# A change to a kernel

A Trainium2 kernel in Tile for eight cores. Each change is traced through the code before it is run; then its result is given, and at the end why.

## The inputs

From the reference program:

~~~python
D_MODEL = 1024
BATCH = 1
SEQ = 1024
DEPTH = 1
GRID_W = 64
CTX_LEN = 256
CHUNK = 64
EPS = 1e-6
NEG_BIG = -1e30
ML_HEADS = 4
ML_QK = D_MODEL // 8
ML_V = D_MODEL // 4
GLA_HEADS = 4
GLA_QK = D_MODEL // 8
GLA_V = D_MODEL // 4
GLA_RANK = 16
GLA_TAU = 16.0
CONV_K = 3
N_GROUPS = 4
EXPERTS_PER_GROUP = 4
N_EXPERTS = N_GROUPS * EXPERTS_PER_GROUP
TOP_K = 2
D_EXPERT = D_MODEL // 2
MOE_BLOCK = 128
ML_QK_W = ML_HEADS * ML_QK
ML_V_W = ML_HEADS * ML_V
GLA_QK_W = GLA_HEADS * GLA_QK
GLA_V_W = GLA_HEADS * GLA_V
IN_SIZES = (ML_QK_W, ML_QK_W, ML_V_W, ML_V_W, 4 * ML_HEADS,
            GLA_QK_W, GLA_QK_W, GLA_V_W, GLA_V_W, 2 * GLA_RANK,
            D_MODEL, D_MODEL)
IN_WIDTH = sum(IN_SIZES)
kernel_name = 'hybrid_mlstm_gla_hmoe_dit'
_drawn_inputs = setup_float32
def setup_float32(seed: int = 0) -> dict:
    key = jax.random.key(0)
    ks = jax.random.split(key, 26)
    def nrm(k, shape, scale):
        return jax.random.normal(k, shape, jnp.float32) * scale
    L = DEPTH
    d = D_MODEL
    inv = d ** -0.5
    gate_offset = jnp.array([0.0, 3.0], jnp.float32)[None, None, :, None]
    return {
        'x': nrm(ks[0], (BATCH, SEQ, d), 1.0),
        'c': nrm(ks[1], (BATCH, d), 1.0),
        'ctx': nrm(ks[2], (BATCH, CTX_LEN, d), 1.0),
        'c_ctx': nrm(ks[3], (d,), 1.0),
        'w_mod': nrm(ks[4], (L, d, 6 * d), 0.5 * inv),
        'b_mod': nrm(ks[5], (L, 6 * d), 0.01),
        'g_norm1': 1.0 + nrm(ks[6], (L, d), 0.1),
        'w_in': nrm(ks[7], (L, d, IN_WIDTH), inv),
        'ml_conv': nrm(ks[8], (L, CONV_K, CONV_K, 2 * ML_QK_W), 1.0 / CONV_K),
        'ml_conv_b': nrm(ks[9], (L, 2 * ML_QK_W), 0.01),
        'b_mgate': (nrm(ks[10], (L, 2, 2, ML_HEADS), 0.1) + gate_offset).reshape(L, 4 * ML_HEADS),
        'ml_norm': 1.0 + nrm(ks[11], (L, ML_V_W), 0.1),
        'gla_w2': nrm(ks[12], (L, 2, GLA_RANK, GLA_QK_W), GLA_RANK ** -0.5),
        'gla_b2': nrm(ks[13], (L, 2, GLA_QK_W), 0.01),
        'gla_norm': 1.0 + nrm(ks[14], (L, GLA_V_W), 0.1),
        'w_proj_m': nrm(ks[15], (L, ML_V_W, d), ML_V_W ** -0.5),
        'w_proj_g': nrm(ks[16], (L, GLA_V_W, d), GLA_V_W ** -0.5),
        'w_out': nrm(ks[17], (L, d, d), inv),
        'g_norm2': 1.0 + nrm(ks[18], (L, d), 0.1),
        'w_grp': nrm(ks[19], (L, d, N_GROUPS), inv),
        'b_grp': nrm(ks[20], (L, N_GROUPS), 0.01),
        'w_rexp': nrm(ks[21], (L, d, N_EXPERTS), inv),
        'b_rexp': nrm(ks[22], (L, N_EXPERTS), 0.01),
        'w_up': nrm(ks[23], (L, N_EXPERTS, d, 2 * D_EXPERT), inv),
        'w_down': nrm(ks[24], (L, N_EXPERTS, D_EXPERT, d), D_EXPERT ** -0.5),
        'g_final': 1.0 + nrm(ks[25], (d,), 0.1),
    }
def setup_float32(seed=0):
    import zlib
    import numpy as np
    out = dict(_drawn_inputs(seed))
    spreads = {}
    factors = {'ctx': 4.483,
     'c_ctx': 6.714,
     'b_mod': 4.567,
     'ml_conv_b': 23.532,
     'ml_norm': 4.913,
     'gla_w2': 2.827,
     'gla_b2': 27.295,
     'gla_norm': 4.153,
     'b_grp': 36.402,
     'b_rexp': 33.886}
    for name, (base, spread) in spreads.items():
        noise = np.random.default_rng([zlib.crc32(name.encode()), seed]).standard_normal(out[name].shape)
        drawn = base * np.exp(spread * noise) if base else spread * noise
        out[name] = __import__('jax').numpy.asarray(drawn.astype(out[name].dtype))
    for name, factor in factors.items():
        out[name] = (out[name] * factor).astype(out[name].dtype)
    return out
def setup_inputs():
    return {k: jnp.asarray(v).astype(jnp.bfloat16) for k, v in setup_float32(0).items()}
~~~

## The kernel

This version passes the check below. Parts that the changes do not touch are left out, as marked.

~~~python
import math
import concourse.bass as bass
from concourse import mybir
from concourse.kernels.custom_comms.mesh import tile_mesh_allgather_device, tile_mesh_alltoall_device, tile_mesh_reducescatter_device
F32 = mybir.dt.float32
BF = mybir.dt.bfloat16
ACT = mybir.ActivationFunctionType
ALU = mybir.AluOpType
AX = mybir.AxisListType
ds = bass.ds
GROUPS = [list(range(8))]
EPS = 1e-6
QSCALE = 128.0 ** -0.5
NEG = -1e30
def input_shard_spec():
    return {}
def kernel(tc, ins, outs):
    nc = tc.nc
    V, S, G, T, Y = nc.vector, nc.scalar, nc.gpsimd, nc.tensor, nc.sync
# ... lines 20 to 24 left out
    def dbg(name, ap):
        hook = globals().get("DBG")
        if hook is not None:
            hook(nc, name, ap)
    def bc(ap, n):
        return ap.unsqueeze(ap.ndim if hasattr(ap, "ndim") else len(ap.shape)).to_broadcast(list(ap.shape) + [n])
    from contextlib import ExitStack
    with ExitStack() as es:
# ... lines 33 to 39 left out
        def pa(shape, dt=F32):
            return psA.tile(shape, dt, name="pa")
        def pb(shape, dt=F32):
            return psB.tile(shape, dt, name="pb")
# ... lines 44 to 57 left out
        S.dma_start(out=xc[:], in_=ins["ctx"][0][ds(pid * 32, 32), :])
# ... lines 59 to 61 left out
        S.dma_start(out=rows[16:24, :], in_=ins["g_norm1"][0, :].rearrange("(k p) -> k p", p=128))
        cb = ins["ml_conv_b"][0, :].rearrange("(j n) -> j n", j=2)
        cw = ins["ml_conv"][0].rearrange("a b n -> (a b) n")
        G.dma_start(out=rows[30:32, :], in_=cb[:, ds(hd * 128, 128)])
        G.dma_start(out=rows[32:41, :], in_=cw[:, ds(hd * 128, 128)])
        G.dma_start(out=rows[41:50, :], in_=cw[:, ds(hd * 128 + 512, 128)])
        G.dma_start(out=rows[50:52, :], in_=ins["gla_b2"][0][:, ds(hd * 128, 128)])
# ... lines 69 to 74 left out
        bg = big.tile([128, 1], BF, name="bg")
        V.memset(bg[:], 0.0)
        for r, off in enumerate([0, 8, 4, 12]):
            Y.dma_start(out=bg[32 * r:32 * r + 1, :], in_=ins["b_mgate"][:, ds(hd + off, 1)])
# ... lines 79 to 98 left out
        def late_loads():
            S.copy(out=wout[0:1, 0, 0:1], in_=vsb[0:1, 4, 0:1])
# ... lines 101 to 105 left out
            Y.dma_start(out=br[:, 0:4], in_=ins["b_grp"][0:1, :].to_broadcast([128, 4]))
            Y.dma_start(out=br[:, 4:20], in_=ins["b_rexp"][0:1, :].to_broadcast([128, 16]))
            Y.dma_start(out=g2b[:], in_=ins["g_norm2"][0:1, :].to_broadcast([128, 1024]))
            Y.dma_start(out=gfb[:], in_=ins["g_final"][:].unsqueeze(0).to_broadcast([128, 1024]))
            Y.dma_start(out=ydram[:, :].rearrange("(p c) (a d) -> p (c a) d", p=128, d=256), in_=zrow[:].unsqueeze(1).to_broadcast([128, 32, 256]))
            for g_ in range(4):
                Y.dma_start(out=wdn[:, g_, :, :], in_=dn_src[g_, ds(jx, 1), ds(hf, 1), :, :, :].squeeze(1).squeeze(0))
        onesf = cst.tile([128, 128], F32, name="onesf")
        G.memset(onesf[:], 1.0)
        idf = cst.tile([128, 128], F32, name="idf")
        G.affine_select(out=idf[:], in_=onesf[:], pattern=[[1, 128]], compare_op=ALU.is_equal, fill=0.0, base=0, channel_multiplier=-1)
        idb = cst.tile([128, 128], BF, name="idb")
        V.tensor_copy(out=idb[:], in_=idf[:])
# ... lines 119 to 123 left out
        G.affine_select(out=utri[:], in_=oneb[:], pattern=[[1, 128]], compare_op=ALU.is_gt, fill=0.0, base=0, channel_multiplier=-1)
# ... lines 125 to 136 left out
        pcols = pb([128, 64], BF)
        T.transpose(pcols[:, 0:52], rows[:, :], idb[0:52, 0:52])
        cols = cst.tile([128, 64], F32, name="cols")
        V.tensor_copy(out=cols[:, 0:52], in_=pcols[:, 0:52])
        cth = cst.tile([128, 16], F32, name="cth")
        S.activation(out=cth[:], in_=cols[:, 0:16], func=ACT.Tanh, scale=0.5)
        V.scalar_tensor_tensor(out=cth[:], in0=cth[:], scalar=1.0, in1=cols[:, 0:16], op0=ALU.add, op1=ALU.mult)
        cs = cst.tile([128, 2, 8], BF, name="cs")
        V.tensor_scalar(out=cs[:].rearrange("p a b -> p (a b)"), in0=cth[:], scalar1=0.5, scalar2=None, op0=ALU.mult)
# ... lines 146 to 150 left out
        V.scalar_tensor_tensor(out=xn[:], in0=xo[:], scalar=1.0, in1=xo[:], op0=ALU.mult, op1=ALU.mult, accum_out=ss[:, 0:1])
        V.scalar_tensor_tensor(out=cn[:], in0=xc[:], scalar=1.0, in1=xc[:], op0=ALU.mult, op1=ALU.mult, accum_out=ss[0:32, 1:2])
# ... lines 153 to 156 left out
        pt = pa([128, 8, 128], BF)
        for k in range(8):
            T.transpose(pt[:, k, :], xn[:, k * 128:(k + 1) * 128], idb[:])
        V.tensor_copy(out=hsend[:, :, 0:128], in_=pt[:])
        pt = pa([128, 8, 32], BF)
        for k in range(8):
            T.transpose(pt[:, k, :], cn[:, k * 128:(k + 1) * 128], idb[0:32, 0:32])
        V.tensor_copy(out=hsend[:, :, 128:160], in_=pt[:])
        hT0 = early.tile([128, 8, 8, 160], BF, name="hT0")
        tile_mesh_allgather_device(tc, hT0[:].rearrange("p r k t -> p r (k t)"), hsend[:].rearrange("p k t -> p (k t)"), "R p f -> S p R f", replica_groups=GROUPS, stream="h")
        def mod_part(p, nv):
            pm = pb([128, 2, 2])
# ... lines 169 to 174 left out
        pm = mod_part(0, 2)
        V.tensor_tensor(out=mine1[:], in0=pm[:], in1=bc(cols[:, 24:26], 2), op=ALU.add)
        tile_mesh_allgather_device(tc, ev1[:], mine1[:].rearrange("p a b -> p (a b)"), "R p f -> S p R f", replica_groups=GROUPS, stream="m")
        sh1 = cst.tile([128, 2, 8], F32, name="sh1")
        A1 = cst.tile([128, 2, 8], F32, name="A1")
        for v in range(2):
            V.tensor_copy(out=sh1[:, v, :].rearrange("p (r b) -> p r b", b=2), in_=ev1[:, 0:4, :].rearrange("p r (b v) -> p r b v", v=2)[:, :, :, v])
            V.scalar_tensor_tensor(out=A1[:, v, :].rearrange("p (r b) -> p r b", b=2), in0=ev1[:, 4:8, :].rearrange("p r (b v) -> p r b v", v=2)[:, :, :, v],
                                   scalar=1.0, in1=cols[:, 16:24].rearrange("p (r b) -> p r b", b=2), op0=ALU.add, op1=ALU.mult)
        hT = hw.tile([128, 8, 1280], BF, name="hT")
# ... lines 185 to 194 stand in the diff
        load_W2()
        SEG = [(0, 256), (256, 512), (768, 512)]
        vsb = big.tile([128, 10, 260], BF, name="vsb")
        G.memset(vsb[:, :, 256:260], 1.0)
        gate = big.tile([128, 8, 256], BF, name="gate")
        pay = big.tile([128, 8, 512], BF, name="pay")
        hss = cst.tile([128, 2, 8], F32, name="hss")
        es1.close()
        def proj_T(lhs, si):
            s0, sn = SEG[si]
            pt = pa([128, 512])
            for k in range(8):
                l = lhs(k)
                T.matmul(pt[0:l.shape[-1], 0:sn], lhsT=l, rhs=hT[:, k, s0:s0 + sn], start=(k == 0), stop=(k == 7))
            return pt
        def proj_vo(c):
            pt = pa([128, 512])
            n = 256 if c < 2 else 512
            for k in range(8):
                T.matmul(pt[:, 0:n], lhsT=hT[:, k, c * 128:(c + 1) * 128], rhs=W[:, k, 256:256 + n], start=(k == 0), stop=(k == 7))
            S.copy(out=vsb[:, c, 0:256], in_=pt[:, 0:256])
            return pt
        def proj_mg(c):
            pt = pa([128, 512])
            for k in range(8):
                T.matmul(pt[:, 0:256], lhsT=hT[:, k, (c + 2) * 128:(c + 3) * 128], rhs=W[:, k, 800:1056], start=(k == 0), stop=(k == 7))
            S.activation(out=pay[:, c, 256:512], in_=pt[:, 0:256], func=ACT.Tanh, scale=0.5)
        wpm = hT[:].rearrange("p k t -> p (k t)")[:, 0:8192].rearrange("p (k n) -> p k n", n=1024)
        wpg = W[:].rearrange("p k t -> p (k t)")[:, 0:8192].rearrange("p (k n) -> p k n", n=1024)
# ... lines 224 to 240 stand in the diff
            with ar as ar, aw as aw:
                nrm = ar.tile([128, 256], BF, name="nrm")
                Y.dma_start(out=nrm[:], in_=ins["ml_norm"][0:1, ds(hd * 256, 256)].to_broadcast([128, 256]))
                for r, off in enumerate([0, 8, 4, 12]):
                    V.tensor_copy(out=wx[:, :, 32 * r:32 * r + 1], in_=W[:, :, ds(hd + 768 + off, 1)])
                nrh = ar.tile([128, 256], BF, name="nrh")
                V.tensor_scalar(out=nrh[:], in0=nrm[:], scalar1=0.5, scalar2=None, op0=ALU.mult)
                qkx = [qkp[:, j, 0:1188].rearrange("p (r c) -> p r c", c=66) for j in range(2)]
                qkc = qkp[:, 1, 1188:1446]
                dgs = ar.tile([128, 18, 128], BF, name="dgs")
                for i in range(18):
                    V.tensor_scalar(out=dgs[:, i, :], in0=idb[:], scalar1=cols[:, 32 + i:33 + i], scalar2=None, op0=ALU.mult)
# ... lines 253 to 267 stand in the diff
                        r0 = 1 + 8 * (si - 1)
# ... lines 269 to 278 stand in the diff
                        if si == 0 and j == 0:
                            continue
                        pt = pa([128, 512])
                        if si == 0:
                            for dx in range(3):
                                T.matmul(pt[:, 0:256], lhsT=dgs[:, j * 9 + 3 + dx, :], rhs=qkc[:, dx:dx + 256], start=(dx == 0), stop=(dx == 2))
                        else:
                            r0 = 8 * (si - 1)
                            for dy in range(3):
                                for dx in range(3):
                                    i = dy * 3 + dx
                                    T.matmul(pt[:].rearrange("p (r c) -> p r c", c=64), lhsT=dgs[:, j * 9 + i, :], rhs=qkx[j][:, r0 + dy:r0 + dy + 8, dx:dx + 64], start=(i == 0), stop=(i == 8))
                        S.activation(out=qk[:, j, s0:s0 + sn], in_=pt[:, 0:sn], func=ACT.Silu, bias=cols[:, 30 + j:31 + j])
                for c in range(10):
                    pt = proj_vo(c)
                    if c == 4:
                        late_loads()
                    if c >= 2:
# ... lines 297 to 336 stand in the diff
                ends = ar.tile([128, 2, 10], F32, name="ends")
                prev = ar.tile([128, 2, 10], F32, name="prev")
                dec = ar.tile([128, 2, 10], F32, name="dec")
                D = ar.tile([128, 2, 8, 128], BF, name="D")
                wq = ar.tile([128, 2, 8, 128], BF, name="wq")
                for d in range(2):
                    r = 32 * d
                    e = 127 if d == 0 else 0
# ... lines 345 to 351 stand in the diff
                        V.tensor_copy(out=prev[:, 0, 1:10], in_=ends[:, 0, 0:9])
                        V.tensor_copy(out=prev[:, 0, 0:1], in_=ends[:, 0, 0:1])
                    else:
                        V.tensor_copy(out=prev[:, 1, 0:9], in_=ends[:, 1, 1:10])
                        V.tensor_copy(out=prev[:, 1, 9:10], in_=ends[:, 1, 0:1])
                        V.tensor_copy(out=prev[:, 1, 1:2], in_=ends[:, 1, 1:2])
                    V.tensor_tensor(out=dec[:, d, :], in0=prev[:, d, :], in1=ends[:, d, :], op=ALU.subtract)
                    for hf in range(2):
                        ps3 = pts[1 + hf][:].rearrange("p (c t) -> p c t", t=128)
                        aD = aw.tile([128, 4, 128], F32, name="aD")
                        V.tensor_tensor(out=aD[:], in0=bc(colt["g"][:, d, 2 + 4 * hf:6 + 4 * hf], 128), in1=ps3, op=ALU.subtract)
                        sg_ = 1 if d == 0 else -1
                        G.affine_select(out=aD[:], in_=aD[:], pattern=[[0, 4], [sg_, 128]], compare_op=ALU.is_ge, fill=NEG, base=0, channel_multiplier=-sg_)
                        S.activation(out=D[:, d, 4 * hf:4 * hf + 4, :], in_=aD[:], func=ACT.Exp)
                        aW = aw.tile([128, 4, 128], F32, name="aW")
                        V.tensor_tensor(out=aW[:], in0=bc(prev[:, d, 2 + 4 * hf:6 + 4 * hf], 128), in1=ps3, op=ALU.subtract)
                        S.activation(out=wq[:, d, 4 * hf:4 * hf + 4, :], in_=aW[:], func=ACT.Exp, bias=lnq[:])
                S.activation(out=dec[:], in_=dec[:], func=ACT.Exp)
                dbg("ml_qk", qk[:])
                kw = ar.tile([128, 2, 10, 128], BF, name="kw")
                for (c0, cn) in ((0, 2), (2, 8)):
                    pt = pb([128, 8, 128], BF)
                    for c in range(cn):
                        T.transpose(pt[:, c, :], qk[:, 1, (c0 + c) * 128:(c0 + c + 1) * 128], idb[:])
                    for d in range(2):
                        V.tensor_tensor(out=kw[:, d, c0:c0 + cn, :], in0=pt[:, 0:cn, :], in1=bc(colt["wu"][:, d, c0:c0 + cn], 128), op=ALU.mult)
                qw = ar.tile([128, 2, 8, 128], BF, name="qw")
                for d in range(2):
                    V.tensor_tensor(out=qw[:, d, :, :], in0=qk[:, 0, 256:1280].rearrange("p (c t) -> p c t", t=128), in1=wq[:, d, :, :], op=ALU.mult)
# ... lines 381 to 383 left out
                for i in range(9):
                    for d in range(2):
                        j, nx = orders[d][i], orders[d][i + 1]
                        pt = pc([128, 257])
                        T.matmul(pt[:], lhsT=kw[:, d, j, :], rhs=vsb[:, j, 0:257], start=True, stop=True)
                        if i == 0:
                            V.tensor_copy(out=Cs[:, d, :], in_=pt[:])
                        else:
                            V.scalar_tensor_tensor(out=Cs[:, d, :], in0=Cs[:, d, :], scalar=dec[:, d, j:j + 1], in1=pt[:], op0=ALU.mult, op1=ALU.add)
                        if nx >= 2:
                            S.copy(out=Cb[:, d, nx - 2, :], in_=Cs[:, d, :])
# ... lines 395 to 420 stand in the diff
            with ar as ar, aw as aw:
                nrm = ar.tile([128, 256], BF, name="gnrm")
                Y.dma_start(out=nrm[:], in_=ins["gla_norm"][0:1, ds(hd * 256, 256)].to_broadcast([128, 256]))
                w2p = ar.tile([32, 2, 128], BF, name="w2p")
                G.memset(w2p[:], 0.0)
                for d in range(2):
                    Y.dma_start(out=w2p[16 * d:16 * d + 16, d, :], in_=ins["gla_w2"][0, d][:, ds(hd * 128, 128)])
                lrT = ar.tile([32, 1280], BF, name="lrT")
                for si, (s0, sn) in enumerate(SEG):
                    pt = proj_T(lambda k: W[:, k, 768:800], si)
                    S.copy(out=lrT[:, s0:s0 + sn], in_=pt[0:32, 0:sn])
# ... lines 432 to 461 left out
                for d in range(2):
                    mn = aw.tile([128, 1280], F32, name="mn", tag="f", bufs=4)
                    ab = aw.tile([128, 1280], F32, name="ab", tag="f", bufs=4)
                    mns.append(mn)
                    abs_.append(ab)
                    for (s0, sn) in SEG:
                        pt = pa([128, 512])
                        T.matmul(pt[:, 0:sn], lhsT=w2p[:, d, :], rhs=lrT[:, s0:s0 + sn], start=True, stop=True)
                        S.activation(out=ab[:, s0:s0 + sn], in_=pt[:, 0:sn], func=ACT.Abs, bias=cols[:, 50 + d:51 + d])
                        V.tensor_scalar(out=mn[:, s0:s0 + sn], in0=pt[:, 0:sn], scalar1=cols[:, 50 + d:51 + d], scalar2=0.0, op0=ALU.add, op1=ALU.min)
                    S.activation(out=ab[:], in_=ab[:], func=ACT.Exp, scale=-1.0)
                for d in range(2):
                    S.activation(out=abs_[d][:], in_=abs_[d][:], func=ACT.Ln, bias=1.0)
                for si in (1, 2):
                    pt = proj_T(lambda k: W[:, k, 0:128], si)
                    S.activation(out=qs[:, 4 * si - 4:4 * si, :], in_=pt[:].rearrange("p (c t) -> p c t", t=128), func=ACT.Copy, scale=QSCALE)
                for si, (s0, sn) in enumerate(SEG):
                    pt = proj_T(lambda k: W[:, k, 128:256], si)
                    S.copy(out=ks[:, s0 // 128:(s0 + sn) // 128, :], in_=pt[:, 0:sn].rearrange("p (c t) -> p c t", t=128))
                for c in range(10):
# ... lines 482 to 484 left out
                    if c >= 2:
                        tg = aw.tile([128, 256], BF, name="gtg")
                        S.activation(out=tg[:], in_=pt[:, 256:512], func=ACT.Tanh, scale=0.5)
                        V.scalar_tensor_tensor(out=tg[:], in0=tg[:], scalar=1.0, in1=pt[:, 256:512], op0=ALU.add, op1=ALU.mult)
                        G.tensor_tensor(out=gate[:, c - 2, :], in0=tg[:], in1=nrh[:], op=ALU.mult)
                for d in range(2):
                    mn, ab = mns[d], abs_[d]
                    V.tensor_tensor(out=mn[:], in0=mn[:], in1=ab[:], op=ALU.subtract)
                    for (s0, sn) in SEG:
                        rm = rmask[:, d, 0:sn // 128, :].rearrange("p a b -> p (a b)")
                        if d == 0:
                            V.tensor_tensor_scan(b[:, s0:s0 + sn], rm, mn[:, s0:s0 + sn], 0.0, ALU.mult, ALU.add)
                        else:
                            V.tensor_tensor_scan(b[:, s0:s0 + sn][:, ::-1], rm[:, ::-1], mn[:, s0:s0 + sn][:, ::-1], 0.0, ALU.mult, ALU.add)
                    dbg("gla_b%d" % d, b[:])
# ... lines 500 to 502 left out
                    S.activation(out=dec[:, d, :], in_=b3[:, :, e], func=ACT.Exp, scale=I16)
                    E = aw.tile([128, 8, 128], BF, name="E", tag="h", bufs=3)
                    S.activation(out=E[:], in_=bx, func=ACT.Exp, scale=I16)
                    V.tensor_tensor(out=qt[:, d, :, :], in0=qs, in1=E[:], op=ALU.mult)
                    t1 = aw.tile([128, 10, 128], F32, name="t1", tag="f", bufs=4)
                    V.tensor_tensor(out=t1[:], in0=b3[:, :, e:e + 1].to_broadcast([128, 10, 128]), in1=b3, op=ALU.subtract)
                    Ek = aw.tile([128, 10, 128], BF, name="Ek", tag="h", bufs=3)
                    S.activation(out=Ek[:], in_=t1[:], func=ACT.Exp, scale=I16)
                    V.tensor_tensor(out=Ek[:], in0=Ek[:], in1=ks, op=ALU.mult)
                    for (c0, cn) in ((0, 2), (2, 8)):
                        pt = pb([128, 8, 128], BF)
                        for c in range(cn):
                            T.transpose(pt[:, c, :], Ek[:, c0 + c, :], idb[:])
                        S.copy(out=kn[:, d, c0:c0 + cn, :], in_=pt[:, 0:cn, :])
                    mid = 15 if d == 0 else 16
                    bs = b[:, 256:1280].rearrange("p (u t) -> p u t", t=32)
                    t2 = aw.tile([128, 8, 128], F32, name="t2", tag="f", bufs=4)
                    t2f = t2[:].rearrange("p a b -> p (a b)")
                    V.tensor_tensor(out=t2f.rearrange("p (u t) -> p u t", t=32), in0=bs, in1=bs[:, :, mid:mid + 1].to_broadcast([128, 32, 32]), op=ALU.subtract)
                    V.tensor_scalar(out=t2f, in0=t2f, scalar1=640.0, scalar2=-640.0, op0=ALU.min, op1=ALU.max)
                    E1 = aw.tile([128, 8, 128], BF, name="E1", tag="h", bufs=3)
                    S.activation(out=E1[:], in_=t2[:], func=ACT.Exp, scale=I16)
                    V.tensor_tensor(out=qh[:, d, :, :], in0=qs, in1=E1[:], op=ALU.mult)
                    E2 = aw.tile([128, 8, 128], BF, name="E2", tag="h", bufs=3)
                    S.activation(out=E2[:], in_=t2[:], func=ACT.Exp, scale=-I16)
                    V.tensor_tensor(out=kh[:, d, :, :], in0=ks[:, 2:10, :], in1=E2[:], op=ALU.mult)
                    for n in range(3):
# ... lines 530 to 534 left out
                        tq = aw.tile([128, 8, 32], F32, name="tq", tag="f", bufs=4)
                        V.tensor_tensor(out=tq[:], in0=bx[:, :, 32 * ts:32 * ts + 32], in1=ref.to_broadcast([128, 8, 32]), op=ALU.subtract)
                        Eq = aw.tile([128, 8, 32], BF, name="Eq", tag="h", bufs=3)
                        S.activation(out=Eq[:], in_=tq[:], func=ACT.Exp, scale=I16)
                        V.tensor_tensor(out=qo[:, d, :, 32 * ts:32 * ts + 32], in0=qs[:, :, 32 * ts:32 * ts + 32], in1=Eq[:], op=ALU.mult)
                        w = k1 - k0
                        tk = aw.tile([128, 8, 96], F32, name="tk", tag="f", bufs=4)
                        V.tensor_tensor(out=tk[:, :, 0:w], in0=ref.to_broadcast([128, 8, w]), in1=bx[:, :, k0:k1], op=ALU.subtract)
                        Ekk = aw.tile([128, 8, 96], BF, name="Ekk", tag="h", bufs=3)
                        S.activation(out=Ekk[:, :, 0:w], in_=tk[:, :, 0:w], func=ACT.Exp, scale=I16)
# ... lines 545 to 548 left out
                for i in range(9):
                    for d in range(2):
                        j, nx = orders[d][i], orders[d][i + 1]
                        pt = pc([128, 257])
                        T.matmul(pt[:, 0:256], lhsT=kn[:, d, j, :], rhs=vsb[:, j, 0:256], start=True, stop=True)
                        if i == 0:
                            V.tensor_copy(out=Cs[:, d, :], in_=pt[:, 0:256])
                        else:
                            V.scalar_tensor_tensor(out=Cs[:, d, :], in0=Cs[:, d, :], scalar=dec[:, d, j:j + 1], in1=pt[:, 0:256], op0=ALU.mult, op1=ALU.add)
                        if nx >= 2:
                            S.copy(out=Cb[:, d, nx - 2, :], in_=Cs[:, d, :])
# ... lines 560 to 566 stand in the diff
                    so = pb([128, 128])
                    for ts in range(4):
                        o = so[:, 32 * ts:32 * ts + 32]
                        mms = []
                        if ts >= 1:
                            mms.append((0, ts - 1))
                        if ts <= 2:
                            mms.append((1, ts))
                        for i, (d, n) in enumerate(mms):
                            T.matmul(o, lhsT=kk[:, d, n, c, :], rhs=qo[:, d, c, 32 * ts:32 * ts + 32], start=(i == 0), stop=(i == len(mms) - 1))
                    pm_ = aw.tile([128, 2, 128], F32, name="pm_")
# ... lines 578 to 589 stand in the diff
            gla()
        post = es.enter_context(tc.sbuf_pool(name="post", bufs=1))
        wk = es.enter_context(tc.sbuf_pool(name="wk2", bufs=2))
        dbg("pay", pay[:])
        rcv = post.tile([128, 8, 512], BF, name="rcv")
        tile_mesh_alltoall_device(tc, rcv[:], pay[:], replica_groups=GROUPS)
        wup = post.tile([128, 4, 8, 512], BF, name="wup")
        V.tensor_copy(out=wup[0:1, :, 0, :].rearrange("p g (s c) -> p g s c", s=2)[:, :, :, 0], in_=rcv[0:1, 0, 0:8].rearrange("p (g s) -> p g s", s=2))
        for g_ in range(4):
            for s_ in range(2):
                Y.dma_start(out=wup[:, g_, :, s_ * 256:(s_ + 1) * 256], in_=up_src[g_, ds(jx, 1), :, :, s_, ds(hf, 1), :].squeeze(3).squeeze(0))
# ... lines 601 to 607 left out
        V.tensor_copy(out=ev2b[:], in_=ev2[:])
        gt1h = gate[:].rearrange("p a b -> p (a b)")[:, 0:1024]
        sh2b = vsb[:].rearrange("p a b -> p (a b)")[:, 0:1024]
        A2b = vsb[:].rearrange("p a b -> p (a b)")[:, 1024:2048]
        gt2b = gate[:].rearrange("p a b -> p (a b)")[:, 1024:2048]
        for which, (p, r0, dst) in enumerate([(0, 0, gt1h), (0, 4, sh2b), (1, 0, A2b), (1, 4, gt2b)]):
            for half in range(2):
                pt = pa([128, 512])
                for kk in range(4):
                    k = half * 4 + kk
                    col = ev2b[:, r0 + k // 2, p * 2 + k % 2:p * 2 + k % 2 + 1]
                    T.matmul(pt[:, kk * 128:(kk + 1) * 128], lhsT=col.to_broadcast([128, 128]), rhs=idb[:], start=True, stop=True)
# ... lines 620 to 626 left out
        def transpose_rows(src, dst, nblk):
            for b0 in range(0, nblk, 8):
                pt = pb([128, 8, 128], BF)
# ... lines 630 to 632 left out
                S.copy(out=dst[:, b0 + 4:b0 + 8, :], in_=pt[:, 4:8, :])
        ym = post.tile([128, 1024], BF, name="ym", tag="ym")
        for n in range(2):
            o = slice(n * 512, (n + 1) * 512)
            p1 = pa([128, 512])
            for k in range(8):
                T.matmul(p1[:], lhsT=rcv[:, k // 2, (k % 2) * 128:(k % 2 + 1) * 128], rhs=wpm[:, k, o], start=(k == 0), stop=(k == 7))
            p2 = pa([128, 512])
# ... lines 641 to 651 left out
        for n in range(2):
            o = slice(n * 512, (n + 1) * 512)
            p1 = pa([128, 512])
# ... lines 655 to 660 left out
        dbg("x2", x2[:])
        V.tensor_tensor(out=st2[:, 2:3], in0=st2[:, 0:1], in1=st2[:, 1:2], op=ALU.add)
        V.tensor_scalar(out=st2[:, 2:3], in0=st2[:, 2:3], scalar1=1.0 / 1024, scalar2=EPS, op0=ALU.mult, op1=ALU.add)
        G.tensor_tensor(out=st2[:, 3:4], in0=st2[:, 2:3], in1=mhalf[:, 0:1], op=ALU.pow)
        h2 = post.tile([128, 1024], BF, name="h2", tag="h2")
        for n in range(2):
            o = slice(n * 512, (n + 1) * 512)
# ... lines 668 to 674 left out
        plg = pb([128, 20])
# ... lines 676 to 678 left out
        V.tensor_tensor(out=lg[:], in0=plg[:], in1=br[:], op=ALU.add)
        dbg("lg", lg[:])
# ... lines 681 to 685 left out
        V.tensor_reduce(out=gm, in_=lg[:, 0:4], axis=AX.X, op=ALU.max)
        V.tensor_scalar(out=eg, in0=lg[:, 0:4], scalar1=gm, scalar2=None, op0=ALU.subtract)
        ohg = rt[:, 8:12]
        V.tensor_scalar(out=ohg, in0=eg, scalar1=0.0, scalar2=None, op0=ALU.is_ge)
        S.activation(out=eg, in_=eg, func=ACT.Exp, accum_out=gs)
        V.tensor_tensor(out=ohg, in0=ohg, in1=desc4[:, 0:4], op=ALU.mult)
        V.tensor_reduce(out=rt[:, 2:3], in_=ohg, axis=AX.X, op=ALU.max)
        V.tensor_scalar(out=ohg, in0=ohg, scalar1=rt[:, 2:3], scalar2=None, op0=ALU.is_equal)
        off = rt[:, 12:16]
        V.tensor_scalar(out=off, in0=ohg, scalar1=1e30, scalar2=-1e30, op0=ALU.mult, op1=ALU.add)
        le = rt[:, 16:32]
        V.tensor_tensor(out=le.rearrange("p (g e) -> p g e", e=4), in0=lg[:, 4:20].rearrange("p (g e) -> p g e", e=4), in1=bc(off, 4), op=ALU.add)
# ... lines 698 to 705 left out
        V.scalar_tensor_tensor(out=le2, in0=oh1, scalar=-2e30, in1=le, op0=ALU.mult, op1=ALU.add)
        first_max(le2, m2, oh2, rt[:, 35:36])
        V.tensor_tensor(out=rt[:, 36:37], in0=m2, in1=m1, op=ALU.subtract)
        S.activation(out=rt[:, 37:38], in_=rt[:, 36:37], func=ACT.Exp)
        V.scalar_tensor_tensor(out=rt[:, 38:39], in0=rt[:, 37:38], scalar=1.0, in1=gs, op0=ALU.add, op1=ALU.mult)
        V.reciprocal(out=rt[:, 39:40], in_=rt[:, 38:39])
        V.tensor_tensor(out=rt[:, 40:41], in0=rt[:, 39:40], in1=rt[:, 37:38], op=ALU.mult)
        wts = rt[:, 96:112]
        V.tensor_scalar(out=wts, in0=oh1, scalar1=rt[:, 39:40], scalar2=None, op0=ALU.mult)
        V.scalar_tensor_tensor(out=wts16[:], in0=oh2, scalar=rt[:, 40:41], in1=wts, op0=ALU.mult, op1=ALU.add)
# ... lines 716 to 725 left out
        V.tensor_copy(out=wj[:], in_=wall[:].rearrange("p r (g j) -> p r g j", j=4)[:, :, :, ds(jx, 1)].squeeze(3))
        mk = post.tile([128, 8, 4], F32, name="mk")
        V.tensor_scalar(out=mk[:], in0=wj[:], scalar1=0.0, scalar2=None, op0=ALU.is_gt)
        mkb = post.tile([128, 8, 4], BF, name="mkb")
        V.tensor_copy(out=mkb[:], in_=mk[:])
        mkf = mkb[:].rearrange("p c g -> p (c g)")
        prk = pb([128, 2, 32])
# ... lines 733 to 735 left out
        V.tensor_copy(out=tot[:], in_=prk[:, 1, :].rearrange("p (c g) -> p g c", g=4))
# ... lines 737 to 739 left out
        V.tensor_tensor(out=nbt[:], in0=inc[:, :, 7:8].to_broadcast([128, 4, 8]), in1=thr[:].unsqueeze(1).to_broadcast([128, 4, 8]), op=ALU.is_gt)
        nb = post.tile([128, 3, 4], F32, name="nb")
        V.tensor_reduce(out=nb[:, 0, :], in_=nbt[:], axis=AX.X, op=ALU.add)
        V.tensor_tensor_scan(nb[:, 1, :], onesf[:, 0:4], nb[:, 0, :], 0.0, ALU.mult, ALU.add)
        V.tensor_tensor(out=nb[:, 2, :], in0=nb[:, 1, :], in1=nb[:, 0, :], op=ALU.subtract)
        gbf = post.tile([1, NB, 4], F32, name="gbf")
        V.tensor_tensor(out=gbf[:], in0=nb[0:1, 1, :].unsqueeze(1).to_broadcast([1, NB, 4]), in1=bc(iob[0:1, 0:NB], 4), op=ALU.is_le)
        gbr = post.tile([1, 16], F32, name="gbr")
        V.tensor_reduce(out=gbr[:, 0:NB], in_=gbf[:], axis=AX.X, op=ALU.add)
        V.tensor_scalar(out=gbr[:, 0:NB], in0=gbr[:, 0:NB], scalar1=3.0, scalar2=None, op0=ALU.min)
        V.tensor_copy(out=gbr[:, NB:NB + 1], in_=nb[0:1, 1, 3:4])
        gbi = post.tile([1, 16], I32, name="gbi")
        V.tensor_copy(out=gbi[:, 0:NB + 1], in_=gbr[:, 0:NB + 1])
        ex = post.tile([128, 4, 8], F32, name="ex")
        V.tensor_tensor(out=ex[:], in0=inc[:], in1=tot[:], op=ALU.subtract)
        V.scalar_tensor_tensor(out=ex[:], in0=bc(nb[:, 2, :], 8), scalar=128.0, in1=ex[:], op0=ALU.mult, op1=ALU.add)
        V.tensor_tensor(out=ex[:], in0=ex[:], in1=prk[:, 0, :].rearrange("p (c g) -> p g c", g=4), op=ALU.add)
        V.tensor_tensor(out=ex[:], in0=ex[:], in1=mk[:].rearrange("p c g -> p g c"), op=ALU.mult)
        pos = post.tile([128, 4, 8], F32, name="pos")
        V.tensor_reduce(out=pos[:, 0, :], in_=ex[:].rearrange("p g c -> p c g"), axis=AX.X, op=ALU.add)
        V.tensor_reduce(out=pos[:, 1, :], in_=mk[:], axis=AX.X, op=ALU.add)
        V.tensor_reduce(out=pos[:, 2, :], in_=wj[:], axis=AX.X, op=ALU.add)
        posi = post.tile([128, 3, 8], I32, name="posi")
        V.tensor_copy(out=posi[:, 0, :], in_=pos[:, 0, :])
        V.tensor_single_scalar(out=posi[:, 1, :], in_=posi[:, 0, :], scalar=7, op=ALU.arith_shift_right)
        V.tensor_single_scalar(out=posi[:, 2, :], in_=posi[:, 0, :], scalar=127, op=ALU.bitwise_and)
        bsl = post.tile([128, 2, 8], F32, name="bsl")
        V.tensor_copy(out=bsl[:], in_=posi[:, 1:3, :])
# ... lines 768 to 771 left out
        V.tensor_tensor(out=ohb[:, :, 3, :], in0=iob[:, 0:NB].unsqueeze(1).to_broadcast([128, 8, NB]), in1=bc(bsl[:, 0, :], NB), op=ALU.is_equal)
        V.tensor_tensor(out=ohb[:, :, 3, :], in0=ohb[:, :, 3, :], in1=bc(pos[:, 1, :], NB), op=ALU.mult)
        V.tensor_scalar(out=ohb[:, :, 0, :], in0=ohb[:, :, 3, :], scalar1=iop[:], scalar2=None, op0=ALU.mult)
        V.tensor_tensor(out=ohb[:, :, 1, :], in0=ohb[:, :, 3, :], in1=bc(iob[:, 0:8], NB), op=ALU.mult)
        V.tensor_tensor(out=ohb[:, :, 2, :], in0=ohb[:, :, 3, :], in1=bc(pos[:, 2, :], NB), op=ALU.mult)
        plist = pb([128, 4, NB])
# ... lines 778 to 780 left out
        V.tensor_copy(out=lst[:], in_=plist[:])
# ... lines 782 to 786 left out
        dbg("idx", idx[:])
# ... lines 788 to 793 left out
        def block(b_, xg, gv):
            xgT = wk.tile([128, 8, 128], BF, name="xgT")
            pt = pb([128, 8, 128], BF)
# ... lines 797 to 799 left out
            S.copy(out=xgT[:, 4:8, :], in_=pt[:, 4:8, :])
            pu = pa([128, 512])
# ... lines 802 to 807 left out
            pt2 = pb([128, 2, 128], BF)
# ... lines 809 to 813 left out
            for n in range(2):
# ... lines 815 to 817 left out
                (S.copy if n else V.tensor_copy)(out=yb[:, n * 512:(n + 1) * 512], in_=py[:])
# ... lines 819 to 833 left out
        for n in range(2):
            o = slice(n * 512, (n + 1) * 512)
# ... lines 836 to 849 left out
~~~

## The check

Each version is built for the chip and then run in the instruction-level simulator with its race detector on. The run must end, and the outputs must be finite and agree with the reference within bounds. A version can fail by a data race, a semaphore race, a deadlock, NaN or inf, wrong values, a read of memory that it has not written, or a refusal by the build. The simulator fills memory that was never written with NaN and refuses most reads of bytes that still belong to an earlier tile. Tile gives a tile its slot at its first write; tiles of one tag take their slots in the order in which the code first writes them, while other ready work may be reordered; a deadlock over slots is found when the kernel is built.

## Change 1, to the kernel above

~~~diff
--- before.py
+++ after.py
@@ -185,10 +185,7 @@
         for k in range(8):
             ox, ix = hT[:, k, 256:1280].rearrange("p (r t) -> p r t", t=128), hT0[:, :, k, 0:128]
             oc, ic = hT[:, k, 0:256].rearrange("p (r t) -> p r t", t=32), hT0[:, :, k, 128:160]
-            if k % 4 == 3:
-                S.activation(out=ox, in_=ix, func=ACT.Identity, scale=A1[:, 0, k:k + 1], bias=sh1[:, 0, k:k + 1])
-            else:
-                V.tensor_scalar(out=ox, in0=ix, scalar1=A1[:, 0, k:k + 1], scalar2=sh1[:, 0, k:k + 1], op0=ALU.mult, op1=ALU.add)
+            V.tensor_scalar(out=ox, in0=ix, scalar1=A1[:, 0, k:k + 1], scalar2=sh1[:, 0, k:k + 1], op0=ALU.mult, op1=ALU.add)
             S.activation(out=oc, in_=ic, func=ACT.Identity, scale=A1[:, 1, k:k + 1], bias=sh1[:, 1, k:k + 1])
         dbg("hT", hT[:])
         V.tensor_copy(out=W[0:1, 0, 256:257], in_=hT0[0:1, 0, 0, 0:1])
@@ -224,17 +221,31 @@
         def load_proj():
             Y.dma_start(out=wpm, in_=ins["w_proj_m"][0].rearrange("(k p) n -> p k n", p=128))
             Y.dma_start(out=wpg, in_=ins["w_proj_g"][0].rearrange("(k p) n -> p k n", p=128))
-        def finish(c, h, aw):
+        def fin_norm(c, h, aw):
             jk = aw.tile([128, 256], BF, name="jk2")
             S.activation(out=jk[:], in_=h, func=ACT.Square, accum_out=hss[:, 0, c:c + 1])
             V.tensor_scalar(out=hss[:, 1, c:c + 1], in0=hss[:, 0, c:c + 1], scalar1=1.0 / 256, scalar2=EPS, op0=ALU.mult, op1=ALU.add)
             G.tensor_tensor(out=hss[:, 1, c:c + 1], in0=hss[:, 1, c:c + 1], in1=mhalf[:, 0:1], op=ALU.pow)
+        def fin_gate(c, h, aw):
             y = aw.tile([128, 256], BF, name="yrow")
             V.scalar_tensor_tensor(out=y[:], in0=h, scalar=hss[:, 1, c:c + 1], in1=gate[:, c, :], op0=ALU.mult, op1=ALU.mult)
+            return y
+        def fin_send(c, y):
             pt = pb([128, 2, 128], BF)
             for b in range(2):
                 T.transpose(pt[:, b, :], y[:, b * 128:(b + 1) * 128], idb[:])
-            V.tensor_copy(out=pay[:, c, 0:256].rearrange("p (b t) -> p b t", t=128), in_=pt[:])
+            S.copy(out=pay[:, c, 0:256].rearrange("p (b t) -> p b t", t=128), in_=pt[:])
+        def out_loop(stage_h, aw):
+            hs, ys = {}, {}
+            for t in range(8 + 2):
+                if t < 8:
+                    hs[t] = stage_h(t)
+                if 1 <= t < 9:
+                    ys[t - 1] = fin_gate(t - 1, hs[t - 1], aw)
+                if t < 8:
+                    fin_norm(t, hs[t], aw)
+                if t >= 2:
+                    fin_send(t - 2, ys[t - 2])
         def mlstm():
             ar = tc.sbuf_pool(name="arm", bufs=1)
             aw = tc.sbuf_pool(name="armw", bufs=3)
@@ -253,15 +264,45 @@
                 gi = ar.tile([33, 1280], F32, name="gi")
                 lf = ar.tile([33, 1280], F32, name="lf")
                 af = ar.tile([33, 1280], F32, name="af")
+                Fc = ar.tile([33, 1280], F32, name="Fc")
+                M = ar.tile([33, 1280], F32, name="M")
+                nbg = ar.tile([128, 1], F32, name="nbg")
+                V.tensor_scalar(out=nbg[:], in0=bg[:], scalar1=-1.0, scalar2=None, op0=ALU.mult)
+                for t_ in (gi, lf, af):
+                    G.memset(t_[:], 0.0)
+                def scan_pos(s0, sn):
+                    return (256 - s0 - sn) if s0 < 256 else (256 + 1280 - s0 - sn)
+                def bview(row, s0, sn):
+                    p0 = scan_pos(s0, sn)
+                    return row[32:33, p0:p0 + sn][:, ::-1]
                 for si, (s0, sn) in enumerate(SEG):
                     pt = proj_T(lambda k: wx[:, k, :], si)
-                    S.activation(out=gi[:, s0:s0 + sn], in_=pt[0:33, 0:sn], func=ACT.Identity, bias=bg[0:33, :])
-                    S.activation(out=lf[:, s0:s0 + sn], in_=pt[64:97, 0:sn], func=ACT.Identity, bias=bg[64:97, :])
-                S.activation(out=af[:], in_=lf[:], func=ACT.Abs)
+                    V.tensor_scalar(out=gi[0:1, s0:s0 + sn], in0=pt[0:1, 0:sn], scalar1=bg[0:1, :], scalar2=None, op0=ALU.add)
+                    V.tensor_scalar(out=bview(gi, s0, sn), in0=pt[32:33, 0:sn], scalar1=bg[32:33, :], scalar2=None, op0=ALU.add)
+                    S.activation(out=af[0:1, s0:s0 + sn], in_=pt[64:65, 0:sn], func=ACT.Abs, bias=bg[64:65, :])
+                    S.activation(out=bview(af, s0, sn), in_=pt[96:97, 0:sn], func=ACT.Abs, bias=bg[96:97, :])
+                    S.activation(out=lf[0:1, s0:s0 + sn], in_=pt[64:65, 0:sn], func=ACT.Relu, scale=-1.0, bias=nbg[64:65, :])
+                    S.activation(out=bview(lf, s0, sn), in_=pt[96:97, 0:sn], func=ACT.Relu, scale=-1.0, bias=nbg[96:97, :])
                 S.activation(out=af[:], in_=af[:], func=ACT.Exp, scale=-1.0)
                 S.activation(out=af[:], in_=af[:], func=ACT.Ln, bias=1.0)
-                V.scalar_tensor_tensor(out=lf[:], in0=lf[:], scalar=0.0, in1=af[:], op0=ALU.min, op1=ALU.subtract)
-                one = onesf[0:33, 0:1].to_broadcast([33, 1280])
+                V.tensor_tensor_scan(Fc[:], lf[:], af[:], 0.0, ALU.add, ALU.add)
+                g = gi
+                V.tensor_tensor(out=g[:], in0=gi[:], in1=Fc[:], op=ALU.add)
+                V.tensor_tensor_scan(M[:], g[:], g[:], NEG, ALU.max, ALU.max)
+                wu = lf
+                V.tensor_tensor(out=wu[:].rearrange("p (c t) -> p c t", t=128), in0=g[:].rearrange("p (c t) -> p c t", t=128),
+                                in1=M[:].rearrange("p (c t) -> p c t", t=128)[:, :, 127:128].to_broadcast([33, 10, 128]), op=ALU.subtract)
+                enm = af
+                V.tensor_tensor(out=enm[:], in0=Fc[:], in1=M[:], op=ALU.subtract)
+                V.tensor_scalar(out=enm[:], in0=enm[:], scalar1=88.0, scalar2=None, op0=ALU.min)
+                for s0, sn in ((0, 256), (256, 1024)):
+                    G.tensor_copy(out=Fc[32:33, s0:s0 + sn], in_=bview(g, s0, sn))
+                S.activation(out=enm[0:1, :], in_=enm[0:1, :], func=ACT.Exp)
+                for s0, sn in ((0, 256), (256, 1024)):
+                    S.activation(out=gi[32:33, s0:s0 + sn], in_=bview(enm, s0, sn), func=ACT.Exp)
+                S.activation(out=wu[0:1, :], in_=wu[0:1, :], func=ACT.Exp)
+                for s0, sn in ((0, 256), (256, 1024)):
+                    S.activation(out=af[32:33, s0:s0 + sn], in_=bview(wu, s0, sn), func=ACT.Exp)
                 for j in range(2):
                     for si in (1, 2):
                         pt = proj_T(lambda k: W[:, k, j * 128:(j + 1) * 128], si)
@@ -269,10 +310,6 @@
                         S.copy(out=qkx[j][:, r0:r0 + 8, 1:65], in_=pt[:].rearrange("p (r c) -> p r c", c=64))
                 pt = proj_T(lambda k: W[:, k, 128:256], 0)
                 S.copy(out=qkc[:, 1:257], in_=pt[:, 0:256])
-                Fc = ar.tile([33, 1280], F32, name="Fc")
-                M = ar.tile([33, 1280], F32, name="M")
-                G.memset(Fc[:], 0.0)
-                G.memset(M[:], 0.0)
                 qk = ar.tile([128, 2, 1280], BF, name="qk")
                 for j in range(2):
                     for si, (s0, sn) in enumerate(SEG):
@@ -297,40 +334,15 @@
                         tg = aw.tile([128, 256], BF, name="tg")
                         S.activation(out=tg[:], in_=pt[:, 256:512], func=ACT.Tanh, scale=0.5)
                         V.scalar_tensor_tensor(out=gate[:, c - 2, :], in0=tg[:], scalar=1.0, in1=nrh[:], op0=ALU.add, op1=ALU.mult)
-                def rv(t, a, b):
-                    return t[32:33, a:b][:, ::-1]
-                def ov(n):
-                    return onesf[32:33, 0:1].to_broadcast([1, n])
-                V.tensor_tensor_scan(Fc[0:1, :], one[0:1, :], lf[0:1, :], 0.0, ALU.mult, ALU.add)
-                V.tensor_tensor_scan(rv(Fc, 0, 256), ov(256), rv(lf, 0, 256), 0.0, ALU.mult, ALU.add)
-                V.tensor_tensor_scan(rv(Fc, 256, 1280), ov(1024), rv(lf, 256, 1280), Fc[32:33, 0:1], ALU.mult, ALU.add)
-                g = gi
-                V.tensor_tensor(out=g[:], in0=gi[:], in1=Fc[:], op=ALU.subtract)
-                V.tensor_tensor_scan(M[0:1, :], g[0:1, :], g[0:1, :], NEG, ALU.max, ALU.max)
-                V.tensor_tensor_scan(rv(M, 0, 256), rv(g, 0, 256), rv(g, 0, 256), NEG, ALU.max, ALU.max)
-                V.tensor_tensor_scan(rv(M, 256, 1280), rv(g, 256, 1280), rv(g, 256, 1280), M[32:33, 0:1], ALU.max, ALU.max)
-                enm = af
-                V.tensor_tensor(out=enm[:], in0=Fc[:], in1=M[:], op=ALU.add)
-                S.activation(out=enm[:], in_=enm[:], func=ACT.Exp, scale=-1.0)
-                wu = lf
-                G.memset(wu[:], 0.0)
-                for d in range(2):
-                    r = 32 * d
-                    Mv = M[r:r + 1, :].rearrange("p (c t) -> p c t", t=128)
-                    e = 127 if d == 0 else 0
-                    V.tensor_tensor(out=wu[r:r + 1, :].rearrange("p (c t) -> p c t", t=128), in0=g[r:r + 1, :].rearrange("p (c t) -> p c t", t=128),
-                                    in1=Mv[:, :, e:e + 1].to_broadcast([1, 10, 128]), op=ALU.subtract)
-                S.activation(out=wu[:], in_=wu[:], func=ACT.Exp)
-                dbg("ml_M", M[:])
-                dbg("ml_g", g[:])
                 colt = {}
-                for nm, row in (("g", g), ("enm", enm), ("wu", wu)):
-                    pt = pa([128, 10, 33])
+                for nm, row, rowb in (("g", g, Fc), ("wu", wu, af), ("enm", enm, gi)):
+                    pts = [pa([128, 10]), pa([128, 10])]
                     for c in range(10):
-                        T.transpose(pt[:, c, :], row[:, c * 128:(c + 1) * 128], idf[0:33, 0:33])
+                        T.matmul(pts[0][:, c:c + 1], lhsT=row[0:1, c * 128:(c + 1) * 128], rhs=onesf[0:1, 0:1], start=True, stop=True)
+                        T.matmul(pts[1][:, c:c + 1], lhsT=rowb[32:33, c * 128:(c + 1) * 128], rhs=onesf[32:33, 0:1], start=True, stop=True)
                     ct = ar.tile([128, 2, 10], F32, name="col" + nm)
                     for d in range(2):
-                        V.tensor_copy(out=ct[:, d, :], in_=pt[:, :, 32 * d])
+                        V.tensor_copy(out=ct[:, d, :], in_=pts[d][:])
                     colt[nm] = ct
                 lnq = ar.tile([128, 1], F32, name="lnq")
                 G.memset(lnq[:], math.log(QSCALE))
@@ -345,7 +357,7 @@
                     pts = []
                     for si, (s0, sn) in enumerate(SEG):
                         pt = pa([128, 512])
-                        T.matmul(pt[:, 0:sn], lhsT=onesf[r:r + 1, :], rhs=M[r:r + 1, s0:s0 + sn], start=True, stop=True)
+                        T.matmul(pt[:, 0:sn], lhsT=onesf[r:r + 1, :], rhs=(M[0:1, s0:s0 + sn] if d == 0 else bview(M, s0, sn)), start=True, stop=True)
                         pts.append(pt)
                         V.tensor_copy(out=ends[:, d, s0 // 128:(s0 + sn) // 128], in_=pt[:, 0:sn].rearrange("p (c t) -> p c t", t=128)[:, :, e])
                     if d == 0:
@@ -395,26 +407,34 @@
                 for c in range(8):
                     proj_mg(c)
                 load_proj()
-                for c in range(8):
-                    sp = pb([128, 128])
-                    cs_ = slice((2 + c) * 128, (3 + c) * 128)
-                    T.matmul(sp[:], lhsT=qk[:, 1, cs_], rhs=qk[:, 0, cs_], start=True, stop=True)
+                P = ar.tile([128, 2, 8, 128], BF, name="P")
+                for h_ in range(2):
+                    sp = pb([128, 4, 128])
+                    for i in range(4):
+                        c = 4 * h_ + i
+                        cs_ = slice((2 + c) * 128, (3 + c) * 128)
+                        T.matmul(sp[:, i, :], lhsT=qk[:, 1, cs_], rhs=qk[:, 0, cs_], start=True, stop=True)
+                    for d in range(2):
+                        V.scalar_tensor_tensor(out=P[:, d, 4 * h_:4 * h_ + 4, :], in0=sp[:], scalar=QSCALE, in1=D[:, d, 4 * h_:4 * h_ + 4, :], op0=ALU.mult, op1=ALU.mult)
+                def stage_h(c):
                     hs = aw.tile([128, 256], F32, name="hs")
+                    rds, nms = [], []
                     for d in range(2):
-                        P = aw.tile([128, 128], BF, name="P")
-                        V.scalar_tensor_tensor(out=P[:], in0=sp[:], scalar=QSCALE, in1=D[:, d, c, :], op0=ALU.mult, op1=ALU.mult)
                         nm = pa([128, 257])
-                        T.matmul(nm[:], lhsT=P[:], rhs=vsb[:, 2 + c, 0:257], start=True, stop=False)
+                        T.matmul(nm[:], lhsT=P[:, d, c, :], rhs=vsb[:, 2 + c, 0:257], start=True, stop=False)
                         T.matmul(nm[:], lhsT=qw[:, d, c, :], rhs=Cb[:, d, c, :], start=False, stop=True)
-                        rd = aw.tile([128, 1], F32, name="rd")
+                        nms.append(nm)
+                        rds.append(aw.tile([128, 1], F32, name="rd%d" % d))
+                    for nm, rd, d in zip(nms, rds, range(2)):
                         V.tensor_scalar(out=rd[:], in0=nm[:, 256:257], scalar1=-1.0, scalar2=colt["enm"][:, d, 2 + c:3 + c], op0=ALU.mult, op1=ALU.max)
+                    for nm, rd in zip(nms, rds):
                         V.tensor_tensor(out=rd[:], in0=rd[:], in1=nm[:, 256:257], op=ALU.max)
+                    for nm, rd in zip(nms, rds):
                         V.reciprocal(out=rd[:], in_=rd[:])
-                        if d == 0:
-                            S.activation(out=hs[:], in_=nm[:, 0:256], func=ACT.Copy, scale=rd[:])
-                        else:
-                            V.scalar_tensor_tensor(out=hs[:], in0=nm[:, 0:256], scalar=rd[:], in1=hs[:], op0=ALU.mult, op1=ALU.add)
-                    finish(c, hs[:], aw)
+                    S.activation(out=hs[:], in_=nms[0][:, 0:256], func=ACT.Copy, scale=rds[0][:])
+                    V.scalar_tensor_tensor(out=hs[:], in0=nms[1][:, 0:256], scalar=rds[1][:], in1=hs[:], op0=ALU.mult, op1=ALU.add)
+                    return hs[:]
+                out_loop(stage_h, aw)
         def gla():
             ar = tc.sbuf_pool(name="garm", bufs=1)
             aw = tc.sbuf_pool(name="garmw", bufs=3)
@@ -560,7 +580,7 @@
                 for c in range(8):
                     proj_mg(c)
                 load_proj()
-                for c in range(8):
+                def scores(c):
                     sd = pa([128, 2, 128])
                     for d in range(2):
                         T.matmul(sd[:, d, :], lhsT=kh[:, d, c, :], rhs=qh[:, d, c, :], start=True, stop=True)
@@ -578,12 +598,18 @@
                     V.tensor_tensor(out=pm_[:], in0=sd[:], in1=msk[:], op=ALU.mult)
                     V.tensor_tensor(out=pm_[:, 0, :], in0=pm_[:, 0, :], in1=so[:], op=ALU.add)
                     P = aw.tile([128, 128], BF, name="gP")
-                    V.tensor_tensor(out=P[:], in0=pm_[:, 0, :], in1=pm_[:, 1, :], op=ALU.add)
+                    G.tensor_tensor(out=P[:], in0=pm_[:, 0, :], in1=pm_[:, 1, :], op=ALU.add)
+                    return P
+                Ps = {0: scores(0)}
+                def stage_h(c):
+                    if c < 7:
+                        Ps[c + 1] = scores(c + 1)
                     nm = pa([128, 256])
-                    T.matmul(nm[:], lhsT=P[:], rhs=vsb[:, 2 + c, 0:256], start=True, stop=False)
+                    T.matmul(nm[:], lhsT=Ps[c][:], rhs=vsb[:, 2 + c, 0:256], start=True, stop=False)
                     T.matmul(nm[:], lhsT=qt[:, 0, c, :], rhs=Cb[:, 0, c, :], start=False, stop=False)
                     T.matmul(nm[:], lhsT=qt[:, 1, c, :], rhs=Cb[:, 1, c, :], start=False, stop=True)
-                    finish(c, nm[:], aw)
+                    return nm[:]
+                out_loop(stage_h, aw)
         with tc.If(pid < 4) as cmp:
             mlstm()
         with cmp.Else():
~~~

### Trace

1. The diff, in order.
 - Modulation: for k = 3 and 7, `ox` moves from `S.activation` to `V.tensor_scalar` (buffers hT0, A1, sh1, hT).
 - `finish` splits into `fin_norm`, `fin_gate` and `fin_send`, driven by `out_loop`. The `pay` copy moves from V to S. Tags jk2, yrow, pb.
 - mLSTM gates: Fc and M move up, nbg is new, gi/lf/af are memset. Row 32 is kept in scan order through `bview`, and the sign of Fc flips.
 - The old Fc/M allocation and the old scans, enm and wu code go.
 - Column transposes become K=1 matmuls into two `pa` tiles. The M broadcast for d=1 reads `bview(M…)`.
 - mLSTM output: P becomes one ar tile; tags rd0 and rd1; two nm tiles per chunk.
 - GLA: `scores` runs one chunk ahead, the final P add moves to G, and nm in PSUM is returned as h.

2. Modulation. For k=3, `out=ox, in_=ix` becomes mult by A1[:,0,3] and add of sh1[:,0,3], the same affine on the same views and the form already used for k=0. All operands are SBUF from partition 0. Closed.

3. Does `bview` index correctly? `scan_pos(0,256)`=0; `scan_pos(256,512)`=1536-768=768; `scan_pos(768,512)`=256; `scan_pos(256,1024)`=256. Token 255 sits at position 0, token 0 at 255, token 1279 at 256, token 256 at 1279. The old code scanned 255..0 and then 1279..256 with the carry in column 0. A single scan over 0..1279 visits the same order with the same carry. The three segments fill [0,256), [768,1280) and [256,768), all 1280 columns.

4. Are rows 1..31 of the 33-row tiles defined? `G.memset(t_[:], 0.0)` fills gi, lf and af first. Those rows get af = exp(0) = 1, then ln 2; Fc climbs to about 887, M equals g, wu is at most 0, and enm is 0. The last Exps touch only rows 0 and 32. Fc and M are first written whole by 33-row scans, so dropping their memsets exposes nothing.

5. Arithmetic. Old log-sigmoid: min(x,0) - ln(1+exp(-|x|)). New lf = relu(-x-b), where nbg = -bg; af = ln(1+exp(-|x+b|)). The scan adds both, so Fc = -F. Then g = gi + Fc is the old gi - F, and enm = Fc - M is the old exponent -(F+M). The cap at 88 keeps exp near 1.65e38, finite in fp32. The gate rows agree: before, lf rows 0 and 32 came from pt 64 and 96, and the new lines take `pt[64:65]` and `pt[96:97]` with bg at the same partitions.
 wu subtracts M at position 127 of every chunk. For row 32, position 127 of chunk 0 is token 128, the token the old code took with e=0 there. Matches.

6. Is bg legal as a VectorE scalar? It is BF, read beside an fp32 PSUM input: `scalar1=bg[0:1, :]`. The Trainium skill (VectorE: DVE Perf Modes) says a [P,1] operand may be read at its own 1-, 2- or 4-byte dtype. One scalar is passed, so no dtype pair has to match. Writes go from partition 32 to 32 on V, and from 96 to 32 on S as the old lf write crossed 64 to 0. S and V both read the bank of `pt`; Tile serializes two engines within a bank.

7. In-place recycling: is a row overwritten before its last reader? Fc[32] takes g reversed after g and enm have read Fc. gi[32] then takes exp(enm reversed); gi is g, whose row 32 the G copy, the M scan and the wu subtraction have read. af[32] then takes exp(wu reversed); af is enm, whose row 32 the two gi activations read in the preceding loop. Each is a write after reads of the same tile, which Tile tracks. Final sources: g in (gi[0], Fc[32]), wu in (lf[0], af[32]), enm in (af[0], gi[32]). The tuple `("g", g, Fc), ("wu", wu, af), ("enm", enm, gi)` names these pairs, and every row 32 is in token order by then.

8. Column matmuls. For c=0, 4, 9: lhsT [1,128], rhs [1,1], output [128,1] at column c. Each has start=True, which clears bits for the bank but not data, and nothing accumulates. Row tile 0 writes pts[0] and row tile 32 writes pts[1]; these are separate PSUM tiles, and the skill's PSUM page records that row tiles sharing a bank collide. They do not share one here.

9. M broadcast for d=1: rhs `bview(M,256,512)` begins at position 1279, token 256, and runs to token 767. Lhs and rhs both start at partition 32. `ends` with e=0 gets the token it got before. Matches.

10. mLSTM output. `sp` [128,4,128] fp32 is 2048 bytes, one bank, with four disjoint complete matmuls. For h_=1, i=3: c=7, tokens 1152..1279, P[:, d, 7]. `stage_h(c)` reads P[:, d, c]. rd is max(max(-n, enm), n), as before, separately for each d. hs is read by fin_gate and fin_norm while at most two are live, against bufs=3.
 SBUF: P adds 4 KiB to ar and releases 3 × 256 bytes in aw. The total cannot be formed from the printed lines.

11. `out_loop` trips. t=0: stage 0, norm 0. t=1: stage 1, gate 0, norm 1. t=4: stage 4, gate 3, norm 4, send 2. t=8: gate 7, send 6. t=9: send 7. gate c always follows norm c, and send follows gate. Two yrow tiles are live against three slots.

12. Can GLA lock over `pa`? First writes run sd0, sd1, nm0, sd2, nm1, sd3, nm2. nm0 is held until gate 0, coded after nm1. Taking only two slots, as a worst case: sd2 takes sd1's slot, freed by `pm_`, and nm1 needs sd2 or nm0 released. sd2's release depends on `pm_` and so on its own scores, not on nm1; gate 0 depends on norm 0, not on nm1. No cycle. The psA and psB counts are left out, but the chain closes even at two. The first trip uses Ps[0] and builds Ps[1]; c=7 skips the look-ahead. gP holds two of three. `so` is read by V before the next one.
 G now adds two slices of `pm_`, which is SBUF, into P, also SBUF; GpSimd has no PSUM operand. Later trips recycle `pm_` only after that read.

13. `S.copy` in fin_send reads bf16 PSUM and writes SBUF `pay`; ScalarE may read PSUM at any dtype. The alltoall reads pay after the If, from the same tile. Names `one`, `rv`, `ov` and `finish` have no printed use left.

14. Weighing: nothing reached a failure. The riskiest access is the recycling of gi, Fc and af row 32 across G, S and PE, closed by the tracked order of `G.tensor_copy(out=Fc[32:33…` before `S.activation(out=gi[32:33…`. What remains is the unformed SBUF total and a builder check on the bf16 scalar. A pass is forecast.

Verdict before the run: it passes the check (chance of passing: 80 in 100).

### Result

The version passed the check.

## Why change 1 passed

A near version produced NaN or inf:

~~~text
concourse.bass_interp.WorkerFailure: Worker process crashed during simulation: 1 (exit code 1), 2 (exit code 1), 3 (exit code 1), 4 (exit code 1)
Worker 1 raised bass_rust.NonfiniteError: dt.float32@aD_739_set:[[512, 128], [1, 512]]_acted has 33024 nonfinite elements, 50.390625%
(The other workers' errors are in this exception's `raised`, and on stderr.)
~~~

From that version to this one:

~~~diff
--- before.py
+++ after.py
@@ -311,8 +311,4 @@
                 pt = proj_T(lambda k: W[:, k, 128:256], 0)
                 S.copy(out=qkc[:, 1:257], in_=pt[:, 0:256])
-                Fc = ar.tile([33, 1280], F32, name="Fc")
-                M = ar.tile([33, 1280], F32, name="M")
-                G.memset(Fc[:], 0.0)
-                G.memset(M[:], 0.0)
                 qk = ar.tile([128, 2, 1280], BF, name="qk")
                 for j in range(2):
~~~

The rule comes from the code: a Python name means whichever tile it was last bound to. The new gate block, up to the `bview(wu…)` Exps, is traced before the convolution. It fills `Fc` and `M`, and later lines read them by those names: `("g", g, Fc)` and `rhs=(M[0:1, s0:s0 + sn] if d == 0 else bview(M, s0, sn))`. The version passes because `Fc = ar.tile(…)` and `M = ar.tile(…)` now stand only in front of that block, and the old pair after `S.copy(out=qkc[:, 1:257]…` is gone.

The near version kept that pair with both memsets. There the later lines read fresh zero tiles. The M broadcast gives 0, so for d=0 `aD` is the bare g, with no maximum subtracted, and `Exp` overflows.

The count fits. Masked entries hold NEG and give 0. The causal mask keeps 128·129/2 = 8256 entries per block, and four blocks make 33024 of 65536, 50.390625 %, as in the message. So every kept entry of that half overflowed. For d=1 the column taken from `Fc` is 0 too, and exp(0) = 1 is finite, so the tile is a d=0 one. Four workers failed, as many as the cores that take `pid < 4`, but the message does not say which worker runs which core.

The trace in hindsight. Steps 4 and 7 decided it: Fc and M are "first written whole by 33-row scans", and the tuple names the pairs still read later. Both hold because the names are not bound again, a risk the trace listed in step 1 (the old allocation goes) but treated only as lost memsets, never as a second binding between the scans and their readers. Recounts agree: 1280·ln 2 is 887, position 127 of chunk 0 is token 128, P takes 4096 bytes. Step 10's SBUF total and step 12's pool counts rested on left-out lines. The pass settles for this build that space sufficed, that no slot deadlock arose and that the bf16 scalar was accepted; the simulator settles nothing there about the chip.

To carry over. When a block of computation moves ahead of the place where its tiles used to be allocated, check that no later allocation rebinds the same Python names before the readers that stayed behind.
